# A change to a kernel

A Trainium2 kernel in Tile for eight cores. Each change is traced through the code before it is run; then its result is given, and at the end why.

## The inputs

From the reference program:

~~~python
D_MODEL = 2048
BATCH = 1
SEQ = 512
DEPTH = 1
CTX_LEN = 256
GRID_W = 64
N_MIXERS = 2
N_HEADS = 16
HEAD_DIM = D_MODEL // N_HEADS
WIN_ROWS = 8
WIN_COLS = 16
Q_COLS = 16
K_COLS = Q_COLS + WIN_COLS
POOL_WINDOWS = (2, 4, 8, 16)
N_POOL_GROUPS = len(POOL_WINDOWS)
POOL_GROUP = D_MODEL // N_POOL_GROUPS
D_FF = -(-8 * D_MODEL // (3 * 256)) * 256
N_ADA = 6
LN_EPS = 1e-5
DN_ALPHA = (2 * DEPTH) ** 0.25
DN_BETA = (8 * DEPTH) ** -0.25
N_NA_LAYERS = len([i for i in range(DEPTH) if i % N_MIXERS == 0])
N_POOL_LAYERS = DEPTH - N_NA_LAYERS
kernel_name = "hybrid_natten_pool_deepnorm_dit"
_drawn_inputs = setup_float32
def setup_float32(seed: int = 0) -> dict:
    key = jax.random.key(0)
    ks = jax.random.split(key, 20)
    f32 = jnp.float32
    def nrm(k, shape, s):
        return jax.random.normal(k, shape, f32) * s
    v_scale = jnp.concatenate([jnp.ones((2 * D_MODEL,), f32), jnp.full((D_MODEL,), DN_BETA, f32)])
    return {
        "x": nrm(ks[0], (BATCH, SEQ, D_MODEL), 1.0),
        "c": nrm(ks[1], (BATCH, D_MODEL), 1.0),
        "ctx": nrm(ks[2], (BATCH, CTX_LEN, D_MODEL), 1.0),
        "c_ctx": nrm(ks[3], (D_MODEL,), 1.0),
        "ada_w": nrm(ks[4], (DEPTH, D_MODEL, N_ADA * D_MODEL), 0.5 * D_MODEL ** -0.5),
        "ada_b": nrm(ks[5], (DEPTH, N_ADA * D_MODEL), 0.02),
        "ln_mix_g": 1.0 + nrm(ks[6], (DEPTH, D_MODEL), 0.02),
        "ln_mix_b": nrm(ks[7], (DEPTH, D_MODEL), 0.02),
        "ln_ffn_g": 1.0 + nrm(ks[8], (DEPTH, D_MODEL), 0.02),
        "ln_ffn_b": nrm(ks[9], (DEPTH, D_MODEL), 0.02),
        "na_w_qkv": nrm(ks[10], (N_NA_LAYERS, D_MODEL, 3 * D_MODEL), D_MODEL ** -0.5) * v_scale,
        "na_w_o": nrm(ks[11], (N_NA_LAYERS, D_MODEL, D_MODEL), DN_BETA * D_MODEL ** -0.5),
        "na_rpb": nrm(ks[12], (N_NA_LAYERS, N_HEADS, 2 * WIN_ROWS - 1, 2 * WIN_COLS - 1), 0.1),
        "pool_w": nrm(ks[13], (N_POOL_LAYERS, N_POOL_GROUPS, POOL_GROUP, POOL_GROUP), DN_BETA * POOL_GROUP ** -0.5),
        "pool_scale": 1.0 + nrm(ks[14], (N_POOL_LAYERS, D_MODEL), 0.05),
        "ffn_w_in": nrm(ks[15], (DEPTH, D_MODEL, 2 * D_FF), D_MODEL ** -0.5),
        "ffn_w_out": nrm(ks[16], (DEPTH, D_FF, D_MODEL), DN_BETA * D_FF ** -0.5),
    }
def setup_float32(seed=0):
    import zlib
    import numpy as np
    out = dict(_drawn_inputs(seed))
    spreads = {}
    factors = {'ctx': 7.255,
     'c_ctx': 3.069,
     'ada_b': 6.55,
     'ln_mix_g': 2.779,
     'ln_mix_b': 2.808,
     'ln_ffn_g': 23.764,
     'ln_ffn_b': 22.959,
     'na_rpb': 200.0}
    for name, (base, spread) in spreads.items():
        noise = np.random.default_rng([zlib.crc32(name.encode()), seed]).standard_normal(out[name].shape)
        drawn = base * np.exp(spread * noise) if base else spread * noise
        out[name] = __import__('jax').numpy.asarray(drawn.astype(out[name].dtype))
    for name, factor in factors.items():
        out[name] = (out[name] * factor).astype(out[name].dtype)
    return out
def setup_inputs():
    return {k: jnp.asarray(v).astype(jnp.bfloat16) for k, v in setup_float32(0).items()}
~~~

## The kernel

This version passes the check below.

~~~python
from contextlib import ExitStack
import concourse.bass as bass
from concourse import mybir
AXES = ("core_a", "core_b", "hbm")
GROUPS = [list(range(8))]
BF = mybir.dt.bfloat16
F32 = mybir.dt.float32
ACTF = mybir.ActivationFunctionType
ALU = mybir.AluOpType
ENG = mybir.EngineType
AX = mybir.AxisListType
ALPHA = 2.0 ** 0.25
EPS = 1e-5
NEG = -1e30
D = 2048
KT = 16
FF = 704
NWARM = 6
def input_shard_spec():
    return {
        "na_rpb": (None, AXES, None, None),
        "na_w_o": (None, None, AXES),
        "ffn_w_out": (None, AXES, None),
    }
def kernel(tc, ins, outs):
    nc = tc.nc
    out = outs[0]
    with ExitStack() as st:
        pp = st.enter_context(tc.sbuf_pool(name="persist", bufs=1))
        ps = st.enter_context(tc.psum_pool(name="psum", bufs=1))
        dp = st.enter_context(tc.tile_pool(name="dram", bufs=1, space=bass.MemoryType.DRAM))
        est = ExitStack()
        ep = est.enter_context(tc.sbuf_pool(name="early", bufs=1))
        def bank(shape, dt=F32, name="bk"):
            return ps.tile(shape, dt, tag="b", bufs=6, name=name)
        def abank(shape, dt=F32, name="ab"):
            return ps.tile(shape, dt, tag="a", bufs=2, name=name)
        st.enter_context(tc.manual_schedule(engines={ENG.PE, ENG.SP, ENG.Activation, ENG.DVE}))
        pid = nc.sync.partition_id()
        trig = []
        def xchg(dst, src, stream, **kw):
            with tc.collective(replica_groups=GROUPS, shared_outs=[dst], sems=1, stream=stream) as cc_:
                (recv,) = cc_.sems
                inc = cc_.remote_dma_broadcast_einops(dst, src, remote_sem=recv, **kw)
                trig.append(cc_.last_trigger)
                cc_.wait_inc(recv, inc, acquire=[dst])
        identf = pp.tile([128, 128], F32, name="identf")
        onesf = pp.tile([128, 128], F32, name="onesf")
        ident = pp.tile([128, 128], BF, name="ident")
        anti = pp.tile([128, 128], BF, name="anti")
        rep16 = pp.tile([16, 128], BF, name="rep16")
        sel8 = pp.tile([8, 128], BF, name="sel8")
        blkq = pp.tile([128, 128], F32, name="blkq")
        nblkq = pp.tile([128, 128], F32, name="nblkq")
        epsr = pp.tile([128, 128], F32, name="epsr")
        onef = pp.tile([128, 1], F32, name="onef")
        ones_row = pp.tile([1, 128], BF, name="ones_row")
        neghalf = pp.tile([128, 4], F32, name="neghalf")
        pad = pp.tile([16, 2, 64], BF, name="pad")
        mk16 = pp.tile([16, 3, 32], BF, name="mk16")
        c_sb = pp.tile([128, 2, 16], BF, name="c_sb")
        nc.scalar.dma_start(out=c_sb[:, 0, :], in_=ins["c"][0].rearrange("(p t) -> p t", t=16))
        nc.scalar.dma_start(out=c_sb[:, 1, :], in_=ins["c_ctx"].rearrange("(p t) -> p t", t=16))
        nc.gpsimd.memset(pad[:], 0.0)
        nc.gpsimd.memset(ones_row[:], 1.0)
        nc.gpsimd.memset(onesf[:], 1.0)
        nc.gpsimd.affine_select(out=ident[:], in_=onesf[:], pattern=[[1, 128]], compare_op=ALU.is_equal,
                                fill=0.0, base=0, channel_multiplier=-1)
        nc.gpsimd.affine_select(out=anti[:], in_=onesf[:], pattern=[[1, 128]], compare_op=ALU.is_equal,
                                fill=0.0, base=-127, channel_multiplier=1)
        nc.gpsimd.affine_select(out=rep16[:], in_=onesf[0:16, :], pattern=[[0, 8], [1, 16]], compare_op=ALU.is_equal,
                                fill=0.0, base=0, channel_multiplier=-1)
        nc.gpsimd.affine_select(out=sel8[:], in_=onesf[0:8, :], pattern=[[0, 16], [1, 8]], compare_op=ALU.is_equal,
                                fill=0.0, base=0, channel_multiplier=-1)
        nc.gpsimd.affine_select(out=identf[:], in_=onesf[:], pattern=[[1, 128]], compare_op=ALU.is_equal,
                                fill=0.0, base=0, channel_multiplier=-1)
        nc.gpsimd.memset(blkq[:], 1.0 / D)
        nc.gpsimd.affine_select(out=blkq[:], in_=blkq[:], pattern=[[-8, 16], [0, 8]], compare_op=ALU.is_ge,
                                fill=0.0, base=0, channel_multiplier=1)
        nc.gpsimd.affine_select(out=blkq[:], in_=blkq[:], pattern=[[8, 16], [0, 8]], compare_op=ALU.is_ge,
                                fill=0.0, base=7, channel_multiplier=-1)
        nc.gpsimd.memset(neghalf[:], -0.5)
        nc.gpsimd.memset(epsr[:], EPS / 128)
        nc.gpsimd.memset(onef[:], 1.0)
        nc.gpsimd.tensor_scalar(nblkq[:], blkq[:], -1.0, None, ALU.mult)
        nc.gpsimd.memset(mk16[:], 0.0)
        for s, j in ((0, 0), (1, 1), (2, 3)):
            m = mk16[:, s, :]
            if j == 1:
                nc.gpsimd.affine_select(out=m, in_=m, pattern=[[1, 32]], compare_op=ALU.is_ge, fill=NEG,
                                        base=-15, channel_multiplier=1)
                nc.gpsimd.affine_select(out=m, in_=m, pattern=[[-1, 32]], compare_op=ALU.is_ge, fill=NEG,
                                        base=30, channel_multiplier=-1)
            elif j == 0:
                nc.gpsimd.affine_select(out=m, in_=m, pattern=[[1, 32]], compare_op=ALU.is_ge, fill=NEG,
                                        base=-7, channel_multiplier=1)
                nc.gpsimd.affine_select(out=m[:, 16:32], in_=m[:, 16:32], pattern=[[-1, 16]], compare_op=ALU.is_ge,
                                        fill=NEG, base=22 - 16, channel_multiplier=-1)
            else:
                nc.gpsimd.affine_select(out=m[:, 0:16], in_=m[:, 0:16], pattern=[[1, 16]], compare_op=ALU.is_ge,
                                        fill=NEG, base=-23, channel_multiplier=1)
                nc.gpsimd.affine_select(out=m, in_=m, pattern=[[-1, 32]], compare_op=ALU.is_ge, fill=NEG,
                                        base=38, channel_multiplier=-1)
        nc.scalar.dma_start(out=pad[0:15, :, 16:47], in_=ins["na_rpb"][0].rearrange("h d x -> d h x"))
        adaw = ins["ada_w"][0].rearrange("(p t) (s c) -> p t s c", t=16, s=6)
        adab = ins["ada_b"].rearrange("o (s c) -> o s c", s=6)
        cols = bass.ds(pid * 256, 256)
        ada1 = []
        def load_ada1(i):
            for s in range(2):
                t = ep.tile([128, 4, 256], BF, tag="ada", bufs=12, name="ada1")
                if i < 3:
                    nc.sync.dma_start(out=t[:], in_=adaw[:, 4 * i:4 * i + 4, s, cols])
                ada1.append(t)
            if i == 3:
                for u in range(2):
                    for s in range(2):
                        nc.sync.dma_start(out=ada1[6 + s][:, 2 * u:2 * u + 2],
                                          in_=adaw[:, 12 + 2 * u:14 + 2 * u, s, cols])
        xs = ep.tile([128, 4, 256], BF, name="xs")
        cs = ep.tile([128, 2, 256], BF, name="cs")
        abrow = pp.tile([1, 6, 256], BF, name="abrow")
        load_ada1(0)
        nc.sync.dma_start(out=xs[:], in_=ins["x"][0].rearrange("(t p) d -> p t d", p=128)[:, :, cols])
        load_ada1(1)
        load_ada1(2)
        nc.sync.dma_start(out=abrow[:], in_=adab[:, :, cols])
        load_ada1(3)
        wq_d = ins["na_w_qkv"][0].rearrange("(k p) (s c) -> k p s c", p=128, s=3)
        wqkv = ep.tile([128, KT, 3, 256], BF, name="wqkv")
        KORD = [2 * R + i for i in range(2) for R in range(8)]
        nc.sync.dma_start(out=cs[:], in_=ins["ctx"][0].rearrange("(t p) d -> p t d", p=128)[:, :, cols])
        scr = dp.tile([2, 16, 64], BF, name="scr")
        th = pp.tile([128, 2, 16], F32, name="th")
        nc.scalar.activation(th[:], c_sb[:], ACTF.Tanh, scale=0.5)
        nc.scalar.dma_start(out=scr[:].rearrange("h d x -> d h x"), in_=pad[:])
        wload = [nc.sync.dma_start(out=wqkv[:, kt], in_=wq_d[kt, :, :, cols]) for kt in KORD[:10]]
        bt = pp.tile([128, 2, 512], BF, name="bt")
        sap = scr[:]
        for h in range(2):
            src = bass.AP(sap.tensor, sap.offset + 1024 * h, [[64, 8], [1, 16], [1, 512]])
            nc.sync.dma_start(out=bt[:, h], in_=src)
        lnv = pp.tile([8, 4, 256], BF, name="lnv")
        for i, n in enumerate(("ln_mix_g", "ln_mix_b", "ln_ffn_g", "ln_ffn_b")):
            nc.sync.dma_start(out=lnv[:, i], in_=ins[n][0].rearrange("(q f) -> q f", q=8))
        for kt in KORD[10:]:
            nc.sync.dma_start(out=wqkv[:, kt], in_=wq_d[kt, :, :, cols])
        sc = pp.tile([128, 16, 2], BF, name="sc")
        s1 = pp.tile([128, 2, 16], F32, name="s1")
        nc.vector.scalar_tensor_tensor(s1[:], th[:], 1.0, c_sb[:], ALU.add, ALU.mult)
        nc.vector.tensor_scalar(sc[:].rearrange("p t v -> p v t"), s1[:], 0.5, None, ALU.mult)
        scf = pp.tile([128, 16], F32, name="scf")
        nc.vector.tensor_scalar(scf[:], s1[:, 0], 0.5, None, ALU.mult)
        onesb = pp.tile([128, 128], BF, name="onesb")
        nc.gpsimd.memset(onesb[:], 1.0)
        scr_b = ep.tile([128, 6, 128], BF, name="scr_b")
        nc.vector.tensor_copy(scr_b[:], sc[:, 10:16, 0:1].to_broadcast([128, 6, 128]))
        pm = abank([128, 2, 2, 2], name="pm")
        pts = [bank([128, 768], BF, name=f"pt{i}") for i in range(2)]
        first = True
        for t in range(16):
            for s in range(2):
                for i in range(2):
                    nc.tensor.matmul(pm[:, s, i], ada1[2 * (t // 4) + s][:, t % 4, i * 128:(i + 1) * 128], sc[:, t, :],
                                     start=first, stop=False, skip_group_check=True)
                    first = False
            if t == 7:
                for i in range(2):
                    for q in range(4):
                        nc.tensor.transpose(pts[i][:, q * 128:(q + 1) * 128], xs[:, q, i * 128:(i + 1) * 128],
                                            ident[:])
        for s in range(2):
            for i in range(2):
                nc.tensor.matmul(pm[:, s, i], abrow[:, s, i * 128:(i + 1) * 128], ones_row[:, 0:2],
                                 start=False, stop=True, skip_group_check=True)
        hx = [ep.tile([128, 8, 512], BF, name=f"hx{i}") for i in range(2)]
        hxc = [ep.tile([128, 8, 256], BF, name=f"hxc{i}") for i in range(2)]
        hm = [ep.tile([128, 512], BF, name=f"hm{i}") for i in range(2)]
        hc = [ep.tile([128, 256], BF, name=f"hc{i}") for i in range(2)]
        def x_send(i):
            ho = hm[i][:].rearrange("p (o r c) -> p r o c", o=8, r=8)
            pi = pts[i][:, 0:512].rearrange("p (r o c) -> p r o c", r=8, o=8)
            nc.vector.tensor_copy(ho[:, 0:4], pi[:, 0:4])
            nc.scalar.copy(ho[:, 4:8], pi[:, 4:8])
            xchg(hx[i][:], hm[i][:], "j2" if i else "j0", repeat="R p f -> S p R f")
        x_send(0)
        mods = pp.tile([128, 8], F32, name="mods")
        mod = pp.tile([128, 8, 8], F32, name="mod")
        nc.scalar.copy(mods[:, 0:4], pm[:, 0].rearrange("p i v -> p (i v)"))
        mop = nc.vector.tensor_scalar(mods[:, 4:8], pm[:, 1].rearrange("p i v -> p (i v)"), 1.0, None, ALU.add)
        tc.add_manual_dep(wload[1].ins, mop.ins.name,
                          mybir.DependencyInfo(mybir.DependencyClass.Sync, mybir.DependencyReason.DATA),
                          reason="weights behind the parameter gather")
        xchg(mod[:], mods[:], "j2", repeat="R p f -> S p R f")
        for i in range(2):
            for q in range(2):
                nc.tensor.transpose(pts[i][:, 512 + q * 128:640 + q * 128], cs[:, q, i * 128:(i + 1) * 128], ident[:])
        def warm(n, rhs=None):
            pw = abank([128, 512], name="pw")
            rhs = g2r[:, 0:2].rearrange("p t f -> p (t f)") if rhs is None else rhs
            for _ in range(n):
                nc.tensor.matmul(pw[:], ident[:], rhs, start=True, stop=True)
        warm(NWARM, xs[:, 0:2].rearrange("p t f -> p (t f)"))
        def c_send(i):
            (nc.scalar.copy if i else nc.vector.tensor_copy)(hc[i][:], pts[i][:, 512:768])
            xchg(hxc[i][:], hc[i][:], "j3" if i else "j1", repeat="R p f -> S p R f")
        ada2 = []
        for t in range(16):
            a = ep.tile([128, 4, 256], BF, tag="ada", bufs=12, name="ada2")
            nc.sync.dma_start(out=a[:], in_=adaw[:, t, 2:6, cols])
            ada2.append(a)
        wo = pp.tile([128, KT, 256], BF, name="wo")
        for i in range(8):
            nc.sync.dma_start(out=wo[:, 2 * i:2 * i + 2],
                              in_=ins["na_w_o"][0].rearrange("(k p) c -> p k c", p=128)[:, 2 * i:2 * i + 2])
        xres = pp.tile([128, 4, 256], BF, name="xres")
        nc.sync.dma_start(out=xres[:], in_=ins["x"][0][bass.ds(pid * 64, 64), :].rearrange(
            "(j a) (q f) -> (a q) j f", j=4, q=8))
        win = pp.tile([128, KT, 2 * FF], BF, name="win")
        win_d = ins["ffn_w_in"][0].rearrange("(k p) (s c) -> k p s c", p=128, s=2)
        for u in range(2):
            for kt in range(KT):
                nc.sync.dma_start(out=win[:, kt, 352 * u:352 * u + 352],
                                  in_=win_d[kt, :, 0, bass.ds(pid * FF + 352 * u, 352)])
                nc.sync.dma_start(out=win[:, kt, FF + 64 + 320 * u:FF + 384 + 320 * u],
                                  in_=win_d[kt, :, 1, bass.ds(pid * FF + 320 * u, 320)])
        nc.sync.dma_start(out=win[:, :, FF:FF + 64],
                          in_=win_d.rearrange("k p s c -> p k s c")[:, :, 1, bass.ds(pid * FF + 640, 64)])
        pmk = abank([128, 96], name="pmk")
        nc.tensor.matmul(pmk[:], rep16[:], mk16[:].rearrange("c s k -> c (s k)"), start=True, stop=True)
        mk = pp.tile([128, 3, 32], BF, name="mk")
        nc.vector.tensor_copy(mk[:].rearrange("p s k -> p (s k)"), pmk[:])
        pk = [bank([128, 512], name=f"pk{h}") for h in range(2)]
        pv = [bank([128, 2, 256], name=f"pv{g}") for g in range(2)]
        pkc = pvc = None
        def mods_of(kt, v):
            R, a = kt // 2, 2 * (kt % 2) + v
            return mod[:, R, a:a + 1], mod[:, R, 4 + a:5 + a]
        biast = pp.tile([128, 2, 3, 4, 64], BF, name="biast")
        def bias_tiles(after):
            OFF = (0, -8, -16)
            for h in range(2):
                btv = bt[:, h].rearrange("p (r x) -> p r x", x=64)
                for s in range(3):
                    for (slot, ok, n) in (((0, 0, 4),) if s != 1 else ((0, 3, 1), (1, 0, 3))):
                        x0 = 16 + OFF[s] + 8 * ok
                        for u in range(n):
                            op = nc.gpsimd.tensor_tensor(
                                out=biast[:, h, s, slot + u].rearrange("p (r c) -> p r c", c=8),
                                in0=btv[:, :, x0 + 8 * u:x0 + 8 * u + 8],
                                in1=mk[:, s, 8 * (ok + u):8 * (ok + u) + 8].unsqueeze(1).to_broadcast([128, 8, 8]),
                                op=ALU.add)
                            for a_ in after:
                                tc.add_manual_dep(op.ins, a_.ins.name,
                                                  mybir.DependencyInfo(mybir.DependencyClass.NoSync,
                                                                       mybir.DependencyReason.DATA),
                                                  reason="bias tiles behind the gathers")
        NDV = 10
        acc = ep.tile([128, 1024], F32, name="acc")
        accb = ep.tile([128, 1024], BF, name="accb")
        def ada2_dve(t):
            w = ada2[t][:].rearrange("p s c -> p (s c)")
            if t == 0:
                nc.vector.tensor_scalar(acc[:], w, scf[:, t:t + 1], None, ALU.mult)
            else:
                dst = accb if t == NDV - 1 else acc
                nc.vector.scalar_tensor_tensor(dst[:], w, scf[:, t:t + 1], acc[:], ALU.mult, ALU.add)
        lnb = pp.tile([128, 4, 256], F32, name="lnb")
        lna = pp.tile([128, 2, 256], F32, name="lna")
        def ln_vec():
            for i in range(2):
                pl = abank([128, 512], name="pl")
                nc.tensor.matmul(pl[:], sel8[:], lnv[:, 2 * i:2 * i + 2].rearrange("q s f -> q (s f)"), start=True,
                                 stop=True)
                nc.scalar.copy(lnb[:, 2 * i:2 * i + 2].rearrange("q s f -> q (s f)"), pl[:])
                if i == 0:
                    nc.scalar.mul(lna[:].rearrange("q s f -> q (s f)"), pl[:], ALPHA)
        for n0 in (0, 8):
            if n0:
                for n_ in range(8, 16):
                    hx_k = hx[1][:, n_ - 8]
                    sh_, sc_ = mods_of(KORD[n_], 0)
                    nc.vector.tensor_scalar(hx_k, hx_k, sc_, sh_, ALU.mult, ALU.add)
                for t in range(NDV):
                    ada2_dve(t)
            for n_ in range(n0, n0 + 8):
                kt = KORD[n_]
                s_, e_ = n_ == 0, n_ == KT - 1
                hx_k = hx[kt % 2][:, kt // 2]
                sh_, sc_ = mods_of(kt, 0)
                if n0 == 0:
                    nc.vector.tensor_scalar(hx_k, hx_k, sc_, sh_, ALU.mult, ALU.add)
                for h in range(2):
                    nc.tensor.matmul(pk[h][:], wqkv[:, kt, 1, h * 128:(h + 1) * 128], hx_k, start=s_, stop=e_)
                for g in range(4):
                    nc.tensor.matmul(pv[g // 2][:, g % 2], hx_k[:, g * 128:(g + 1) * 128], wqkv[:, kt, 2],
                                     start=s_ and g % 2 == 0, stop=e_, skip_group_check=True)
                if n_ == 2:
                    c_send(0)
                elif n_ == 3:
                    x_send(1)
                elif n_ == 5:
                    c_send(1)
                    del pts[:]
                    bias_tiles(trig[-2:])
            if n0:
                ln_vec()
            else:
                pkc = bank([128, 2, 256], name="pkc")
                pvc = bank([128, 2, 256], name="pvc")
            for n_ in range(n0, n0 + 8):
                kt = KORD[n_]
                s_, e_ = n_ == 0, n_ == KT - 1
                hc_k = hxc[kt % 2][:, kt // 2]
                sh_, sc_ = mods_of(kt, 1)
                nc.scalar.activation(hc_k, hc_k, ACTF.Identity, scale=sc_, bias=sh_)
                for h in range(2):
                    nc.tensor.matmul(pkc[:, h], wqkv[:, kt, 1, h * 128:(h + 1) * 128], hc_k, start=s_ and h == 0,
                                     stop=e_, skip_group_check=True)
                for g in range(2):
                    nc.tensor.matmul(pvc[:, g], hc_k[:, g * 128:(g + 1) * 128], wqkv[:, kt, 2],
                                     start=s_ and g == 0, stop=e_, skip_group_check=True)
        kT = pp.tile([128, 2, 512], BF, name="kT")
        kcT = pp.tile([128, 2, 256], BF, name="kcT")
        V = pp.tile([128, 4, 256], BF, name="V")
        Vm = pp.tile([128, 2, 256], BF, name="Vm")
        Vc = pp.tile([128, 2, 256], BF, name="Vc")
        nc.scalar.copy(kT[:, 0], pk[0][:])
        nc.scalar.copy(kT[:, 1], pk[1][:])
        nc.scalar.copy(V[:, 0:2], pv[0][:])
        nc.scalar.copy(V[:, 2:4], pv[1][:])
        nc.scalar.copy(kcT[:], pkc[:])
        nc.scalar.copy(Vc[:], pvc[:])
        nc.gpsimd.tensor_copy(Vm[0:64, 0], V[0:64, 2])
        nc.gpsimd.tensor_copy(Vm[64:128, 0], V[64:128, 0])
        nc.gpsimd.tensor_copy(Vm[0:64, 1], V[0:64, 3])
        nc.gpsimd.tensor_copy(Vm[64:128, 1], V[64:128, 1])
        qT = pp.tile([128, 2, 512], BF, name="qT")
        SCL = 128.0 ** -0.5
        pqs = {}
        def q_unit(hf, h, u):
            if u == 0:
                pqs[hf, h] = abank([128, 256], name="pq")
            pq = pqs[hf, h]
            for n_ in range(4 * u, 4 * u + 4):
                kt = KORD[n_]
                nc.tensor.matmul(pq[:], wqkv[:, kt, 0, h * 128:(h + 1) * 128],
                                 hx[kt % 2][:, kt // 2, hf * 256:(hf + 1) * 256], start=n_ == 0, stop=n_ == KT - 1)
            if u == 3:
                for jj in range(2):
                    j = 2 * hf + jj
                    qo = qT[:, h, j * 128:(j + 1) * 128].rearrange("p (r o c) -> p o r c", r=8, o=2)
                    qi = pq[:, jj * 128:(jj + 1) * 128].rearrange("p (o r c) -> p o r c", r=8, o=2)
                    if jj == 0:
                        nc.scalar.mul(qo, qi, SCL)
                    else:
                        nc.vector.tensor_scalar(qo, qi, SCL, None, ALU.mult)
        def q_head(hf, h):
            for u in range(4):
                q_unit(hf, h, u)
        oTs = [pp.tile([128, 2, 128], BF, name=f"oTs{j}") for j in range(4)]
        ST = {}
        def att_s(j, h, post=True):
            s = bank([128, 512], name="sc_ps")
            qv = qT[:, h, j * 128:(j + 1) * 128]
            ko = kT[:, h].rearrange("p (o x) -> p o x", o=8)
            nc.tensor.matmul(s[:, 256:512], qv, kcT[:, h], start=True, stop=True)
            if j in (0, 3):
                o0 = 0 if j == 0 else 4
                nc.tensor.matmul(s[:, 0:256], qv, ko[:, o0:o0 + 4], start=True, stop=False)
            else:
                o0 = 1 if j == 1 else 3
                nc.tensor.matmul(s[:, 0:64], qv, ko[:, o0 + 3], start=True, stop=False)
                nc.tensor.matmul(s[:, 64:256], qv, ko[:, o0:o0 + 3], start=False, stop=False)
            sl = (0, 1, 1, 2)[j]
            nc.tensor.matmul(s[:, 0:256], anti[:], biast[:, h, sl].rearrange("p o x -> p (o x)"), start=False,
                             stop=True)
            ST[j, h] = s
            if post:
                att_p(j, h)
        def att_p(j, h):
            s = ST[j, h]
            nm = pp.tile([128, 1], F32, tag="nm", bufs=4, name="nm")
            nc.vector.tensor_reduce(nm[:], s[:], AX.X, ALU.max, negate=True)
            P = pp.tile([128, 512], BF, tag="P", bufs=4, name="P")
            rs = pp.tile([128, 1], F32, tag="rs", bufs=4, name="rs")
            nc.scalar.activation(P[:], s[:], ACTF.Exp, bias=nm[:], accum_out=rs[:])
            ST[j, h] = (P, rs)
        def att_n(j, h):
            P, rs = ST[j, h]
            ri = pp.tile([128, 1], F32, tag="ri", bufs=4, name="ri")
            nc.vector.reciprocal(ri[:], rs[:])
            nc.vector.tensor_scalar(P[:], P[:], ri[:], None, ALU.mult)
        def att_t(j, h):
            P, rs = ST[j, h]
            pt = bank([128, 512], BF, name="ptp")
            for t in range(4):
                nc.tensor.transpose(pt[:, t * 128:(t + 1) * 128], P[:, t * 128:(t + 1) * 128], ident[:])
            PT = pp.tile([128, 512], BF, tag="PT", bufs=2, name="PT")
            nc.scalar.copy(PT[:], pt[:])
            ST[j, h] = PT
        def att_o(j, h):
            PT = ST.pop((j, h))
            hs = slice(h * 128, (h + 1) * 128)
            tl = [(V[:, 0, hs], V[:, 1, hs]), (Vm[:, 0, hs], V[:, 1, hs]), (Vm[:, 1, hs], V[:, 2, hs]),
                  (V[:, 2, hs], V[:, 3, hs])][j]
            po = bank([128, 128], name="po")
            vs = [tl[0], tl[1], Vc[:, 0, hs], Vc[:, 1, hs]]
            for t in range(4):
                nc.tensor.matmul(po[:], vs[t], PT[:, t * 128:(t + 1) * 128], start=t == 0, stop=t == 3)
            nc.vector.tensor_copy(oTs[j][:, h], po[:])
        psm = [None, None]
        def ada2_unit(t):
            if t == NDV:
                psm[:] = [abank([128, 512], name=f"a2{i}") for i in range(2)]
            for i in range(2):
                nc.tensor.matmul(psm[i][:], scr_b[:, t - NDV], ada2[t][:, 2 * i:2 * i + 2].rearrange("p s c -> p (s c)"),
                                 start=t == NDV, stop=False)
            if t == 15:
                for i in range(2):
                    nc.tensor.matmul(psm[i][:], onesb[:], accb[:, 512 * i:512 * i + 512], start=False, stop=False)
                for i in range(2):
                    nc.tensor.matmul(psm[i][:], ones_row[:],
                                     abrow[:, 2 + 2 * i:4 + 2 * i].rearrange("p s c -> p (s c)"), start=False,
                                     stop=True)
        a2r = pp.tile([128, 2, 256], F32, name="a2r")
        g1r = pp.tile([128, 256], F32, name="g1r")
        g2r = pp.tile([128, 8, 256], BF, name="g2r")
        A2 = pp.tile([128, 256], F32, name="A2")
        B2 = pp.tile([128, 256], F32, name="B2")
        def ada2_send():
            a2s = pp.tile([16, 2, 256], F32, name="a2s")
            g2s = pp.tile([128, 256], BF, name="g2s")
            nc.scalar.copy(g1r[:], psm[0][:, 0:256])
            nc.vector.tensor_copy(a2s[:, 0], psm[0][0:16, 256:512])
            nc.vector.tensor_scalar(a2s[:, 1], psm[1][0:16, 0:256], 1.0, None, ALU.add)
            nc.scalar.copy(g2s[:], psm[1][:, 256:512])
            xchg(a2r[:], a2s[:], "j2", repeat="R a s f -> S (a R) s f")
            xchg(g2r[:], g2s[:], "j3", repeat="R p f -> S p R f")
        def ln_mods():
            nc.vector.tensor_tensor(A2[:], lnb[:, 0], a2r[:, 1], ALU.mult)
            nc.vector.tensor_tensor(B2[:], lnb[:, 1], a2r[:, 1], ALU.mult)
            nc.vector.tensor_tensor(B2[:], B2[:], a2r[:, 0], ALU.add)
        oTr, ysd = {}, {}
        yrec = [pp.tile([128, 2, 256], BF, name=f"yr{i}") for i in range(2)]
        def gather_o(j):
            oTr[j] = pp.tile([128, 8, 256], BF, tag="oTr", bufs=2, name="oTr")
            xchg(oTr[j][:], oTs[j][:].rearrange("p h t -> p (h t)"), f"j{j}", repeat="R p f -> S p R f")
        def wo_j(j):
            py = bank([128, 256], name="py")
            for k in range(KT):
                nc.tensor.matmul(py[:], oTr[j][:, k // 2, (k % 2) * 128:(k % 2 + 1) * 128], wo[:, k], start=k == 0,
                                 stop=k == KT - 1)
            ysd[j] = pp.tile([128, 256], BF, tag="ysd", bufs=2, name="ysd")
            nc.vector.tensor_tensor(ysd[j][:], py[:], g1r[:], ALU.mult)
            xchg(yrec[j // 2][:, j % 2], ysd[j][:], f"j{j}", rearrange="R (S a) f -> S (a R) f")
        A = [(0, 0), (0, 1), (1, 0), (1, 1)]
        B = [(2, 0), (2, 1), (3, 0), (3, 1)]
        q_head(0, 0)
        q_head(0, 1)
        att_s(*A[0])
        ada2_unit(10)
        ada2_unit(11)
        att_s(*A[1])
        att_n(*A[0])
        ada2_unit(12)
        ada2_unit(13)
        att_t(*A[0])
        att_s(*A[2])
        att_n(*A[1])
        ada2_unit(14)
        ada2_unit(15)
        ada2_send()
        att_t(*A[1])
        att_o(*A[0])
        att_s(*A[3])
        att_n(*A[2])
        q_unit(1, 0, 0)
        q_unit(1, 0, 1)
        att_t(*A[2])
        att_o(*A[1])
        gather_o(0)
        att_n(*A[3])
        q_unit(1, 0, 2)
        q_unit(1, 0, 3)
        att_t(*A[3])
        att_o(*A[2])
        q_unit(1, 1, 0)
        att_o(*A[3])
        gather_o(1)
        q_unit(1, 1, 1)
        q_unit(1, 1, 2)
        wo_j(0)
        ln_mods()
        q_unit(1, 1, 3)
        est.close()
        LN = {}
        def ln_in(key, y_ap, nj, res, alpha):
            st0 = pp.tile([128, 1], F32, tag="lns0", bufs=2, name="lns0")
            st1 = pp.tile([128, 1], F32, tag="lns1", bufs=2, name="lns1")
            sq = pp.tile([128, nj, 256], BF, tag=f"lnq{nj}", bufs=1, name="lnq")
            if res is None:
                t = y_ap
            else:
                t = pp.tile([128, nj, 256], F32, tag=f"lnt{nj}", bufs=2, name="lnt")
            for jj in range(nj):
                if res is None:
                    nc.vector.tensor_reduce(st0[:], t[:, jj], AX.X, ALU.add)
                else:
                    nc.vector.scalar_tensor_tensor(t[:, jj], res[:, jj], alpha, y_ap[:, jj], ALU.mult, ALU.add,
                                                   accum_out=st0[:])
                nc.scalar.activation(sq[:, jj], t[:, jj], ACTF.Square, accum_out=st1[:])
            LN[key] = (t, st0, st1)
        def ln_stat(key, nj):
            t, st0, st1 = LN[key]
            pst = abank([128, 3], name="pst")
            nc.tensor.matmul(pst[:, 2:3], epsr[:], onef[:], start=True, stop=False, skip_group_check=True)
            nc.tensor.matmul(pst[:, 0:1], nblkq[:], st0[:], start=False, stop=True, skip_group_check=True)
            nc.tensor.matmul(pst[:, 1:2], blkq[:], st0[:], start=False, stop=True, skip_group_check=True)
            nc.tensor.matmul(pst[:, 2:3], blkq[:], st1[:], start=False, stop=True, skip_group_check=True)
            mv = pp.tile([128, 3], F32, tag="lnm", bufs=2, name="lnm")
            nc.vector.tensor_copy(mv[:], pst[:])
            ve = pp.tile([128, 1], F32, tag="lnve", bufs=2, name="lnve")
            nc.vector.scalar_tensor_tensor(ve[:], mv[:, 0:1], mv[:, 1:2], mv[:, 2:3], ALU.mult, ALU.add)
            rstd = pp.tile([128, 1], F32, tag="lnr", bufs=2, name="lnr")
            nc.gpsimd.tensor_tensor(out=rstd[:], in0=ve[:], in1=neghalf[:, 0:1], op=ALU.pow)
            LN[key] = (t, mv, rstd)
        def ln_out(key, nj, outs_):
            t, mv, rstd = LN[key]
            us = {}
            for n_, (dst, g, b) in enumerate(outs_):
                for jj in range(nj):
                    u = pp.tile([128, 256], F32, tag=f"lnu{n_}", bufs=2, name="lnu")
                    nc.vector.scalar_tensor_tensor(u[:], t[:, jj], mv[:, 0:1], g, ALU.add, ALU.mult)
                    us[jj] = u
                for jj in range(nj):
                    op = nc.vector.scalar_tensor_tensor(dst[:, jj], us[jj][:], rstd[:, jj:jj + 1], b, ALU.mult,
                                                        ALU.add)
            return op
        h2b = {}
        def ln1_a(j):
            hf, jj = j // 2, j % 2
            ln_in(("m", j), yrec[hf][:, jj:jj + 1], 1, xres[:, j:j + 1], ALPHA)
        def ln1_b(j):
            ln_stat(("m", j), 1)
        def ln1_c(j):
            h2b[j] = pp.tile([128, 1, 256], BF, tag="h2b", bufs=2, name="h2b")
            ln_out(("m", j), 1, [(h2b[j], A2[:], B2[:])])
        def ln1_d(j):
            hf, jj = j // 2, j % 2
            pt = abank([128, 2, 128], BF, name="pth")
            for i in range(2):
                nc.tensor.transpose(pt[:, i], h2b[j][:, 0, i * 128:(i + 1) * 128], ident[:])
            hs = pp.tile([128, 2, 8, 16], BF, tag="hs", bufs=2, name="hs")
            nc.scalar.copy(hs[:].rearrange("p i q a -> p i a q"), pt[:].rearrange("p i (a q) -> p i a q", q=8))
            xchg(h2r[hf][:, jj].rearrange("p R i q a -> p R (i q a)"), hs[:].rearrange("p i q a -> p (i q a)"),
                 f"j{j}", repeat="R p f -> S p R f")
        def ln1_e(j):
            hf, jj = j // 2, j % 2
            ln_out(("m", j), 1, [(x1a[hf][:, jj:jj + 1], lna[:, 0], lna[:, 1])])
        ln1_a(0)
        wo_j(1)
        ln1_b(0)
        ln1_c(0)
        ln1_a(1)
        lp = st.enter_context(tc.sbuf_pool(name="late", bufs=1, reuse_waits="tile"))
        wout = lp.tile([128, 6, D], BF, name="wout")
        wout_d = ins["ffn_w_out"][0]
        for m in range(6):
            r0 = m * 128 if m < 5 else FF - 128
            for s in range(4):
                nc.sync.dma_start(out=wout[:, m, s * 512:(s + 1) * 512],
                                  in_=wout_d[r0:r0 + 128, s * 512:(s + 1) * 512])
        x1a = [lp.tile([128, 2, 256], F32, name=f"x1{i}") for i in range(2)]
        h2r = [lp.tile([128, 2, 8, 2, 8, 16], BF, name=f"h2r{i}") for i in range(2)]
        aT = [lp.tile([128, 6, 2, 8, 16], BF, name=f"aT{i}") for i in range(2)]
        for i in range(2):
            nc.vector.memset(aT[i][0:64, 5], 0.0)
        def ffn_in(hf, m):
            pg = bank([128, 2, 256], name="pg")
            sg = lp.tile([128, 256], F32, tag="sg", bufs=2, name="sg")
            def rhs(kt):
                return h2r[hf][:, :, :, kt % 2, kt // 2]
            if m < 5:
                for s in range(2):
                    c0 = (0, FF + 64)[s] + m * 128
                    for kt in range(KT):
                        nc.tensor.matmul(pg[:, s], win[:, kt, c0:c0 + 128], rhs(kt), start=kt == 0, stop=kt == KT - 1)
                nc.scalar.activation(sg[:], pg[:, 0], ACTF.Silu)
                nc.vector.tensor_tensor(aT[hf][:, m].rearrange("p j R a -> p (j R a)"), sg[:], pg[:, 1], ALU.mult)
            else:
                for kt in range(KT):
                    nc.tensor.matmul(pg[:, 0], win[:, kt, 640:768], rhs(kt), start=kt == 0, stop=kt == KT - 1)
                nc.scalar.activation(sg[64:128], pg[0:64, 0], ACTF.Silu)
                nc.vector.tensor_tensor(aT[hf][64:128, m].rearrange("p j R a -> p (j R a)"), sg[64:128],
                                        pg[64:128, 0], ALU.mult)
        y2r, fins = {}, {}
        def ffn_out(j):
            hf, jj = j // 2, j % 2
            y2 = lp.tile([128, 8, 256], BF, tag="y2", bufs=2, name="y2")
            cut = [(0, 512), (512, 512), (1024, 512)] + ([(1536, 256), (1792, 256)] if j == 3 else [(1536, 512)])
            for c0, w in cut:
                po = bank([128, w], name="po2")
                for m in range(6):
                    nc.tensor.matmul(po[:], aT[hf][:, m, jj].rearrange("p R a -> p (R a)"), wout[:, m, c0:c0 + w],
                                     start=m == 0, stop=m == 5)
                nc.vector.tensor_tensor(y2[:].rearrange("p q f -> p (q f)")[:, c0:c0 + w], po[:],
                                        g2r[:].rearrange("p q f -> p (q f)")[:, c0:c0 + w], ALU.mult)
            rc = lp.tile([128, 8, 256], BF, tag="rc", bufs=2, name="rc")
            xchg(rc[:], y2[:], f"j{j}", rearrange="R (S a) q f -> S (a q) R f")
            y2r[j] = rc
        oview = out[0].rearrange("(R j a) (q f) -> j (a q) R f", R=8, j=4, q=8)
        def fin_a(j, on_pe):
            hf, jj = j // 2, j % 2
            if on_pe:
                pr = bank([128, 1, 256], name="pr")
                nc.tensor.matmul(pr[:, 0], identf[:], x1a[hf][:, jj], start=True, stop=False)
                for R in range(8):
                    nc.tensor.matmul(pr[:, 0], ident[:], y2r[j][:, R], start=False, stop=R == 7)
                ln_in(("f", j), pr, 1, None, 1.0)
            else:
                pr = lp.tile([128, 1, 256], F32, tag="prs", bufs=1, name="prs")
                nc.vector.tensor_reduce(pr[:, 0], y2r[j][:].rearrange("p R f -> p f R"), AX.X, ALU.add)
                ln_in(("f", j), pr, 1, x1a[hf][:, jj:jj + 1], 1.0)
        def fin_b(j):
            ln_stat(("f", j), 1)
            ob = lp.tile([128, 1, 256], BF, tag="ob", bufs=2, name="ob")
            obop = ln_out(("f", j), 1, [(ob, lnb[:, 2], lnb[:, 3])])
            fin = lp.tile([128, 8, 256], BF, tag="fin", bufs=2, name="fin")
            xchg(fin[:], ob[:, 0], f"j{j}", repeat="R p f -> S p R f")
            fins[j] = (obop, nc.sync.dma_start(out=oview[j], in_=fin[:]))
        att_s(*B[0], post=False)
        ln1_d(0)
        att_s(*B[1], post=False)
        ln1_b(1)
        att_p(*B[0])
        ln1_c(1)
        att_s(*B[2], post=False)
        ln1_d(1)
        att_p(*B[1])
        att_n(*B[0])
        att_s(*B[3], post=False)
        att_p(*B[2])
        att_n(*B[1])
        att_t(*B[0])
        att_p(*B[3])
        att_n(*B[2])
        ffn_in(0, 0)
        att_t(*B[1])
        att_o(*B[0])
        att_n(*B[3])
        att_t(*B[2])
        att_o(*B[1])
        gather_o(2)
        ffn_in(0, 1)
        att_t(*B[3])
        att_o(*B[2])
        att_o(*B[3])
        gather_o(3)
        ln1_e(0)
        ln1_e(1)
        ffn_in(0, 2)
        wo_j(2)
        wo_j(3)
        ln1_a(2)
        ffn_in(0, 3)
        ln1_b(2)
        ln1_c(2)
        ln1_a(3)
        ffn_in(0, 4)
        ln1_d(2)
        ln1_b(3)
        ln1_c(3)
        ffn_in(0, 5)
        ln1_d(3)
        ln1_e(2)
        ln1_e(3)
        ffn_out(0)
        ffn_out(1)
        ffn_in(1, 0)
        ffn_in(1, 1)
        fin_a(0, False)
        ffn_in(1, 2)
        fin_b(0)
        fin_a(1, False)
        ffn_in(1, 3)
        ffn_in(1, 4)
        fin_b(1)
        ffn_in(1, 5)
        ffn_out(2)
        ffn_out(3)
        fin_a(2, True)
        fin_b(2)
        fin_a(3, True)
        fin_b(3)
        tc.add_manual_dep(fins[2][1].ins, fins[3][0].ins.name,
                          mybir.DependencyInfo(mybir.DependencyClass.Sync, mybir.DependencyReason.DATA),
                          reason="store behind the last gather")
~~~

## The check

Each version is built for the chip and then run in the instruction-level simulator with its race detector on. The run must end, and the outputs must be finite and agree with the reference within bounds. A version can fail by a data race, a semaphore race, a deadlock, NaN or inf, wrong values, a read of memory that it has not written, or a refusal by the build. The simulator fills memory that was never written with NaN and refuses most reads of bytes that still belong to an earlier tile. Tile gives a tile its slot at its first write; tiles of one tag take their slots in the order in which the code first writes them, while other ready work may be reordered; a deadlock over slots is found when the kernel is built.

## Change 1, to the kernel above

~~~diff
--- before.py
+++ after.py
@@ -197,7 +197,7 @@
                 nc.tensor.transpose(pts[i][:, 512 + q * 128:640 + q * 128], cs[:, q, i * 128:(i + 1) * 128], ident[:])
         def warm(n, rhs=None):
             pw = abank([128, 512], name="pw")
-            rhs = g2r[:, 0:2].rearrange("p t f -> p (t f)") if rhs is None else rhs
+            rhs = wo[:, 0:2].rearrange("p t f -> p (t f)") if rhs is None else rhs
             for _ in range(n):
                 nc.tensor.matmul(pw[:], ident[:], rhs, start=True, stop=True)
         warm(NWARM, xs[:, 0:2].rearrange("p t f -> p (t f)"))
@@ -281,6 +281,10 @@
                     hx_k = hx[1][:, n_ - 8]
                     sh_, sc_ = mods_of(KORD[n_], 0)
                     nc.vector.tensor_scalar(hx_k, hx_k, sc_, sh_, ALU.mult, ALU.add)
+                for n_ in range(8, 16):
+                    hc_k = hxc[1][:, n_ - 8]
+                    sh_, sc_ = mods_of(KORD[n_], 1)
+                    nc.scalar.activation(hc_k, hc_k, ACTF.Identity, scale=sc_, bias=sh_)
                 for t in range(NDV):
                     ada2_dve(t)
             for n_ in range(n0, n0 + 8):
@@ -313,7 +317,8 @@
                 s_, e_ = n_ == 0, n_ == KT - 1
                 hc_k = hxc[kt % 2][:, kt // 2]
                 sh_, sc_ = mods_of(kt, 1)
-                nc.scalar.activation(hc_k, hc_k, ACTF.Identity, scale=sc_, bias=sh_)
+                if n0 == 0:
+                    nc.scalar.activation(hc_k, hc_k, ACTF.Identity, scale=sc_, bias=sh_)
                 for h in range(2):
                     nc.tensor.matmul(pkc[:, h], wqkv[:, kt, 1, h * 128:(h + 1) * 128], hc_k, start=s_ and h == 0,
                                      stop=e_, skip_group_check=True)
@@ -428,15 +433,16 @@
         g2r = pp.tile([128, 8, 256], BF, name="g2r")
         A2 = pp.tile([128, 256], F32, name="A2")
         B2 = pp.tile([128, 256], F32, name="B2")
+        g2s = pp.tile([128, 256], BF, name="g2s")
+        def g2_send():
+            xchg(g2r[:], g2s[:], "j0", repeat="R p f -> S p R f")
         def ada2_send():
             a2s = pp.tile([16, 2, 256], F32, name="a2s")
-            g2s = pp.tile([128, 256], BF, name="g2s")
             nc.scalar.copy(g1r[:], psm[0][:, 0:256])
             nc.vector.tensor_copy(a2s[:, 0], psm[0][0:16, 256:512])
             nc.vector.tensor_scalar(a2s[:, 1], psm[1][0:16, 0:256], 1.0, None, ALU.add)
             nc.scalar.copy(g2s[:], psm[1][:, 256:512])
             xchg(a2r[:], a2s[:], "j2", repeat="R a s f -> S (a R) s f")
-            xchg(g2r[:], g2s[:], "j3", repeat="R p f -> S p R f")
         def ln_mods():
             nc.vector.tensor_tensor(A2[:], lnb[:, 0], a2r[:, 1], ALU.mult)
             nc.vector.tensor_tensor(B2[:], lnb[:, 1], a2r[:, 1], ALU.mult)
@@ -459,40 +465,37 @@
         q_head(0, 0)
         q_head(0, 1)
         att_s(*A[0])
+        att_s(*A[1])
+        att_n(*A[0])
         ada2_unit(10)
         ada2_unit(11)
-        att_s(*A[1])
-        att_n(*A[0])
         ada2_unit(12)
-        ada2_unit(13)
         att_t(*A[0])
         att_s(*A[2])
         att_n(*A[1])
-        ada2_unit(14)
-        ada2_unit(15)
-        ada2_send()
+        ada2_unit(13)
         att_t(*A[1])
         att_o(*A[0])
         att_s(*A[3])
         att_n(*A[2])
-        q_unit(1, 0, 0)
-        q_unit(1, 0, 1)
+        ada2_unit(14)
         att_t(*A[2])
         att_o(*A[1])
         gather_o(0)
         att_n(*A[3])
-        q_unit(1, 0, 2)
-        q_unit(1, 0, 3)
+        ada2_unit(15)
         att_t(*A[3])
         att_o(*A[2])
-        q_unit(1, 1, 0)
+        q_unit(1, 0, 0)
         att_o(*A[3])
         gather_o(1)
-        q_unit(1, 1, 1)
-        q_unit(1, 1, 2)
+        ada2_send()
+        for u in range(1, 4):
+            q_unit(1, 0, u)
         wo_j(0)
         ln_mods()
-        q_unit(1, 1, 3)
+        wo_j(1)
+        q_head(1, 1)
         est.close()
         LN = {}
         def ln_in(key, y_ap, nj, res, alpha):
@@ -559,7 +562,6 @@
             hf, jj = j // 2, j % 2
             ln_out(("m", j), 1, [(x1a[hf][:, jj:jj + 1], lna[:, 0], lna[:, 1])])
         ln1_a(0)
-        wo_j(1)
         ln1_b(0)
         ln1_c(0)
         ln1_a(1)
@@ -645,6 +647,7 @@
         att_t(*B[0])
         att_p(*B[3])
         att_n(*B[2])
+        g2_send()
         ffn_in(0, 0)
         att_t(*B[1])
         att_o(*B[0])
~~~

### Trace

**Step 1, the hunks.**
- Hunk 1: the default `rhs` in `warm` becomes `wo[:, 0:2]` instead of `g2r`.
- Hunk 2: eight ACT activations on `hxc[1]` are inserted at `n0 == 8`, before `ada2_dve`.
- Hunk 3: the activation inside the context loop now runs only when `n0 == 0`.
- Hunk 4: `g2s` (SBUF, 512 bytes per partition) moves out of `ada2_send`; the `g2r` exchange moves to `g2_send` and from stream `j3` to `j0`.
- Hunk 5: `ada2_unit(10..15)`, `ada2_send`, the `q_unit(1, ·, ·)` calls and `wo_j(1)` are reordered. Touched: PSUM tag `a` (2 slots: `psm`, `pq`), tag `b` (6 slots), `ysd`, `yrec[0]`, `oTr`.
- Hunk 6: the old `wo_j(1)` after `ln1_a(0)` is removed.
- Hunk 7: `g2_send()` is called before `ffn_in(0, 0)`.

**Step 2, hunk 1.** Does `warm` read `wo` before it exists? The only call is `warm(NWARM, xs[:, 0:2]...)`, which passes `rhs`, so the default is never evaluated. The line is dead.

**Step 3, hunks 2 and 3.** Is each `hxc` block modulated exactly once, with its own parameters? `KORD[8..15]` is 1, 3, …, 15. For `n_ = 8`, kt = 1, kt // 2 = 0, and the new code uses `hxc[1][:, 0]`. For `n_ = 11`, kt = 7 and index 3 on both sides; for `n_ = 15`, kt = 15 and index 7. Both forms take `mods_of(kt, 1)`. The trips with `n0 == 0` keep the old activation, on `hxc[0]`. Every block gets one activation before its matmuls.

Could moving it earlier on ACT close a wait cycle? The data come from `c_send(1)`, issued at `n_ == 5` of the first pass. Its source copy `hc[1]` is an ACT instruction written earlier still, and it reads `pts[1]`, finished by early transposes. In `hxc[1]` the in-place write follows the receive by the `acquire=[dst]` in `xchg`. Nothing that ACT waits for here lies behind it.

**Step 4, hunks 4 and 7.** Who writes `g2s` and `g2r` before they are read? `nc.scalar.copy(g2s[:], psm[1][:, 256:512])` is in `ada2_send`, called before `g2_send`. `g2r` is read only in `ffn_out`, whose first call is `ffn_out(0)`, after `g2_send`. Shapes agree: [128, 256] from eight ranks fills [128, 8, 256]. Stream `j0` then carries `gather_o(0)`, `wo_j(0)`, `ln1_d(0)`, `g2_send`, `ffn_out(0)` and `fin_b(0)`, in the same order on every core. The values are not disturbed.

**Step 5, hunk 5, tag `b`.** The first-write order is sc(A0), sc(A1), pt(A0), sc(A2), pt(A1), po(A0), sc(A3), pt(A2), po(A1), pt(A3), po(A2), po(A3), py0, py1. Up to py0 this is the old order, because the old list also had only `ada2_unit` and `q_unit` calls between those entries. Each tile has its reader in the function that writes it, or in `att_p` called from `att_s`, so six slots are enough for this sequence.

**Step 6, hunk 5, tag `a`.** Which tiles hold the two slots, and until when? `abank` uses `tag="a", bufs=2`. The sequence is pq(0,0), pq(0,1), `psm[0]`, `psm[1]`, pq(1,0).

- pq(0,0) and pq(0,1) are read at u == 3 by the scaled copies into `qT`. Those precede `att_s(*A[0])`, so their slots are released for `psm`.
- `ada2_unit(10)` creates both `psm` tiles and writes both. Units 11 to 15 accumulate into them; unit 15 ends with `stop=True`. Both slots are now taken.
- The only readers of `psm` are in `ada2_send`: for `psm[0]`, `nc.scalar.copy(g1r[:], psm[0][:, 0:256])` and `nc.vector.tensor_copy(a2s[:, 0], psm[0][0:16, 256:512])`; for `psm[1]`, the DVE `tensor_scalar` and the ACT copy to `g2s`.

A tile's release depends on all its accessors, so neither slot is free until those reads are done.

**Step 7, where the third tile is first written.** The new text reads:

`att_o(*A[2])`
`q_unit(1, 0, 0)`
`att_o(*A[3])`
`gather_o(1)`
`ada2_send()`

`q_unit(1, 0, 0)` has u == 0, so it calls `abank([128, 256], name="pq")` and starts matmuls for n_ = 0 to 3. This is a third live tile in a two-slot tag, and its first write comes before the reads that free either slot. In the old text `ada2_send()` stood before `q_unit(1, 0, 0)`.

**Step 8, can the write just wait?** Waiting is harmless only if the reads can proceed meanwhile. PE, ACT and DVE are all named in `tc.manual_schedule(engines={...})`; the text of that call's implementation is not printed, and its name and arguments say that these engines keep the written order.

- PE: matmuls of `q_unit(1, 0, 0)` wait for a `psm` slot. Behind them in PE order stand the four `po` matmuls of `att_o(*A[3])`.
- DVE: `nc.vector.tensor_copy(oTs[j][:, h], po[:])` of `att_o(*A[3])` needs those `po` matmuls. Behind it in DVE order stand `a2s[:, 0]` from `psm[0]` and `a2s[:, 1]` from `psm[1]`.
- Slots: `psm[0]` needs the first DVE copy, `psm[1]` the second.

So PE waits for the slot, the slot for DVE, DVE for the `oTs` copy, and that copy for PE. Could the other slot help? No: both `psm` tiles have a DVE reader in the same place. Could ACT free one alone? Its copy to `g1r` can run, but each tile still has its DVE reader outstanding.

**Step 9, the way out that remains.** If PE were allowed to move `att_o(*A[3])` ahead of the blocked `q_unit`, the cycle would open: `po` is in tag `b`, and pq would still be the next first write of tag `a`. The manual order on PE speaks against that.

**Step 10, the rest of hunks 5 and 6.** `wo_j(1)` needs `oTr[1]` from `gather_o(1)`, `g1r` from `ada2_send`, and `wo`; all stand before it. `ysd` has two slots for j = 0 and 1. `ln1_a(1)` still follows `wo_j(1)`. `q_head(1, 1)` reads `hx` and `wqkv` before `est.close()`, so no early-pool tile is used after its close. `ada2[10..15]` are loaded into tag `ada` slots whose earlier owners do not depend on the moved units. None of these adds a fault.

**Step 11, weighing.** One fault stands, the slot cycle over tag `a`, and it does not depend on timing: it is present in the written order itself, so it should be met while the kernel is built, before any value is computed. The forecast is a deadlock over the PSUM slots at `q_unit(1, 0, 0)`; the doubt left is only whether the builder may reorder PE work under the manual schedule.

Verdict before the run: it deadlocks (chance of passing: 5 in 100).

### Result

The version deadlocked.

~~~text
concourse.bass_interp.DeadlockException: Deadlock detected!
Tile pq_898 (needed by I-899, InstMatmult from kernel.py::352) is waiting for a slot of tag 'a' of pool 'psum' (bufs=2); all of that tag's slots are held by a20_800, a21_801.
If the tiles on a line above must be live at the same time, raise bufs= for their tag or give some of them another tag.
Core 0, ins I-900, InstMatmult from kernel.py::352 deadlocked waiting for instruction I-899, InstMatmult from kernel.py::352 to start in instruction I-900
Core 0, ins I-901, InstMatmult from kernel.py::352 deadlocked waiting for instruction I-900, InstMatmult from kernel.py::352 to start in instruction I-901
Core 0, ins I-904, InstMatmult from kernel.py::415 deadlocked waiting for instruction I-902, InstMatmult from kernel.py::352 to start in instruction I-904
Core 0, ins I-905, InstMatmult from kernel.py::415 deadlocked waiting for instruction I-904, InstMatmult from kernel.py::415 to start in instruction I-905
Core 0, ins I-906, InstMatmult from kernel.py::415 deadlocked waiting for instruction I-905, InstMatmult from kernel.py::415 to start in instruction I-906
Core 0, ins I-908, InstTensorCopy from kernel.py::416 deadlocked waiting for instruction I-907, InstMatmult from kernel.py::415 to complete in instruction I-908
Core 0, ins I-912, InstRemoteDMABroadcastHostgenTriggerAnt from kernel.py::44 deadlocked waiting for instruction I-908, InstTensorCopy from kernel.py::416 to complete in instruction I-912
Core 0, ins I-913, InstRemoteWaitInc from kernel.py::46 deadlocked waiting for instruction I-912, InstRemoteDMABroad
~~~

## Trying a fix

Steps 7 and 8 found it: pq_898 of q_unit(1, 0, 0) needs a tag 'a' slot, a20_800 and a21_801 hold both, and copy I-908 stands before their DVE reads. A repair must put ada2_send first; moving the unit keeps gather_o(1) ahead of that send.

~~~diff
--- before.py
+++ after.py
@@ -487,10 +487,8 @@
         att_t(*A[3])
         att_o(*A[2])
-        q_unit(1, 0, 0)
         att_o(*A[3])
         gather_o(1)
         ada2_send()
-        for u in range(1, 4):
-            q_unit(1, 0, u)
+        q_head(1, 0)
         wo_j(0)
         ln_mods()
~~~

All readers of both psm tiles now precede the third first write of tag 'a', and their PE and DVE predecessors need no slot of that tag. The four q units keep their accumulation order; the pq tiles then follow two at most. Tag 'b' keeps its order and SBUF totals are untouched. The remaining risk is a fault hidden behind the deadlock, perhaps in the g2r exchange moved to j0; its source and destination each have a single writer, so a pass is likely. Chance of passing: 87 in 100.

The patched version passed the check.

The run confirms that the deadlock is gone and that no other fault of the version fails the check; the patched version was not run on a chip. The patch cures the fault. "A repair must put ada2_send first" is too strong: `q_unit(1, 0, 0)` after `att_o(*A[3])` but before `ada2_send()` would also open the cycle. Given up are the unit's matmuls between `att_o(*A[2])` and `att_o(*A[3])`.

## Why change 1 failed

A new tile of a full tag may wait only for readers that can run without it. The two slots come from `bufs=2` in `abank`, and the written order on PE and DVE from `manual_schedule`. Before the change `ada2_send()` stood ahead of `q_unit(1, 0, 0)`, so every reader of `psm` was already placed when the next tile of the tag was first written.

On a chip. The build stops while the instructions are being ordered, so no program exists and nothing reaches a chip.

The trace in hindsight. Two lists are incomplete, without harm: step 4's list for stream `j0` leaves out `x_send(0)`, which comes first on it, and step 5's "only `ada2_unit` and `q_unit` calls" passes over `att_n`, `gather_o` and `ada2_send`, none of which writes a tile of tag `b`. Steps 6 to 8 decided the case, and they hold.

Step 9's way out, PE running `att_o(*A[3])` ahead of the blocked `q_unit`, rested on the unprinted text of `manual_schedule`. The message closes it: I-904 waits for I-902 to start, so PE kept the written order. That also settles the doubt left in step 11.

Steps 2 to 5 and 10 closed the other hunks. The patched version keeps them, apart from the place of `q_unit(1, 0, 0)`, and passes, which agrees with those steps.

To carry over. When calls are reordered on manually scheduled engines, list for each tag the tiles still unread at every new first write. If they fill `bufs`, check that their last readers do not queue behind work that waits for that write.
